# A change to a kernel

A Trainium2 kernel in Tile for eight cores. Each change is traced through the code before it is run; then its result is given, and at the end why.

## The inputs

From the reference program:

~~~python
D_MODEL = 1024
BATCH = 1
SEQ = 1024
DEPTH = 1
GRID_W = 64
CTX_LEN = 256
HEAD_DIM = 64
N_Q_HEADS = 8
N_KV_HEADS = 2
Q_PER_KV = N_Q_HEADS // N_KV_HEADS
ATTN_WIDTH = N_Q_HEADS * HEAD_DIM
KV_WIDTH = N_KV_HEADS * HEAD_DIM
WINDOW = 128
BLOCK = 128
ROPE_BASE = 10000.0
ROPE_PAIRS = HEAD_DIM // 4
CONV_WIDTH = D_MODEL // 2
CONV_K = 3
PEER_HEADS = 8
PEER_KEY_DIM = 256
PEER_N_KEYS = 128
PEER_N_EXPERTS = PEER_N_KEYS * PEER_N_KEYS
PEER_TOPK = 16
PEER_CHUNK = 128
N_MOD = 6
EPS = 1e-6
NEG_INF = -1e30
PROJ_SIZES = (ATTN_WIDTH, KV_WIDTH, KV_WIDTH, CONV_WIDTH, CONV_WIDTH, CONV_WIDTH, D_MODEL, D_MODEL)
PROJ_WIDTH = sum(PROJ_SIZES)
PROJ_SPLITS = tuple(int(s) for s in np.cumsum(PROJ_SIZES)[:-1])
KV_START = ATTN_WIDTH
KV_END = ATTN_WIDTH + 2 * KV_WIDTH
kernel_name = "hybrid_swa_shortconv_peer_dit_layer"
_drawn_inputs = setup_float32
def setup_float32(seed: int = 0) -> dict:
    key = jax.random.key(0)
    ks = jax.random.split(key, 19)
    def nrm(k, shape, s):
        return jax.random.normal(k, shape, jnp.float32) * s
    return {
        "x": nrm(ks[0], (BATCH, SEQ, D_MODEL), 1.0),
        "c": nrm(ks[1], (BATCH, D_MODEL), 1.0),
        "ctx": nrm(ks[2], (BATCH, CTX_LEN, D_MODEL), 1.0),
        "c_ctx": nrm(ks[3], (D_MODEL,), 1.0),
        "w_mod": nrm(ks[4], (DEPTH, D_MODEL, N_MOD * D_MODEL), D_MODEL ** -0.5),
        "b_mod": nrm(ks[5], (DEPTH, N_MOD * D_MODEL), 0.02),
        "norm1_g": 1.0 + nrm(ks[6], (DEPTH, D_MODEL), 0.02),
        "norm2_g": 1.0 + nrm(ks[7], (DEPTH, D_MODEL), 0.02),
        "w_in": nrm(ks[8], (DEPTH, D_MODEL, PROJ_WIDTH), D_MODEL ** -0.5),
        "attn_sink": nrm(ks[9], (DEPTH, N_Q_HEADS), 1.0),
        "conv_w": nrm(ks[10], (DEPTH, CONV_K, CONV_WIDTH), CONV_K ** -0.5),
        "w_attn_out": nrm(ks[11], (DEPTH, ATTN_WIDTH, D_MODEL), ATTN_WIDTH ** -0.5),
        "w_conv_out": nrm(ks[12], (DEPTH, CONV_WIDTH, D_MODEL), CONV_WIDTH ** -0.5),
        "w_mix_out": nrm(ks[13], (DEPTH, D_MODEL, D_MODEL), D_MODEL ** -0.5),
        "peer_w_q": nrm(ks[14], (DEPTH, D_MODEL, PEER_HEADS * PEER_KEY_DIM), D_MODEL ** -0.5),
        "peer_sub_keys": nrm(ks[15], (DEPTH, PEER_HEADS, 2, PEER_N_KEYS, PEER_KEY_DIM // 2),
                             (PEER_KEY_DIM // 2) ** -0.5),
        "peer_u": nrm(ks[16], (DEPTH, PEER_N_EXPERTS, D_MODEL), D_MODEL ** -0.5),
        "peer_v": nrm(ks[17], (DEPTH, PEER_N_EXPERTS, D_MODEL), 0.5),
        "final_g": 1.0 + nrm(ks[18], (D_MODEL,), 0.02),
    }
def setup_float32(seed=0):
    import zlib
    import numpy as np
    out = dict(_drawn_inputs(seed))
    spreads = {}
    factors = {'attn_sink': 8.0, 'final_g': 2.917}
    for name, (base, spread) in spreads.items():
        noise = np.random.default_rng([zlib.crc32(name.encode()), seed]).standard_normal(out[name].shape)
        drawn = base * np.exp(spread * noise) if base else spread * noise
        out[name] = jnp.asarray(drawn.astype(out[name].dtype))
    for name, factor in factors.items():
        out[name] = (out[name] * factor).astype(out[name].dtype)
    return out
def setup_inputs():
    return {k: jnp.asarray(v).astype(jnp.bfloat16) for k, v in setup_float32(0).items()}
~~~

## The kernel

This version passes the check below. Parts that the changes do not touch are left out, as marked.

~~~python
import numpy as np
import ml_dtypes
import concourse.bass as bass
from concourse import mybir
F32 = mybir.dt.float32
BF = mybir.dt.bfloat16
I32 = mybir.dt.int32
U32 = mybir.dt.uint32
ALU = mybir.AluOpType
ACT = mybir.ActivationFunctionType
AX = mybir.AxisListType
RG = [list(range(8))]
NEG = -1.0e30
def input_shard_spec():
    A = ("core_a", "core_b", "hbm")
    return {
        "w_mod": (None, None, A),
        "peer_v": (None, A, None),
    }
def _tables():
    pos = np.arange(-128, 1152)
    row = np.floor_divide(pos, 64).astype(np.float32)
# ... lines 23 to 60 left out
def kernel(tc, ins, outs):
    nc = tc.nc
    pid = nc.sync.partition_id()
    V, S, G, T = nc.vector, nc.scalar, nc.gpsimd, nc.tensor
# ... lines 65 to 69 left out
    def coll(dst, src, **kw):
        with tc.collective(replica_groups=RG, shared_outs=[dst], sems=1) as cc:
            (r,) = cc.sems
            inc = cc.remote_dma_broadcast_einops(dst, src, remote_sem=r, **kw)
            last["wait"] = cc.wait_inc(r, inc, acquire=[dst])
    x_d, w_in = ins["x"][0], ins["w_in"][0]
    with tc.sbuf_pool(name="P0", bufs=1) as P0:
        cst = P0.tile([128, 384], BF, name="cst")
        idf = P0.tile([128, 256], F32, name="idf")
        G.memset(idf[:, 128:256], 1.0)
        ident, perm, ones = cst[:, 0:128], cst[:, 128:256], cst[:, 256:384]
        vT = P0.tile([128, 92], F32, name="vT")
        modC = P0.tile([128, 48], F32, name="modC")
        a2 = P0.tile([128, 8], F32, name="a2")
        x2T = P0.tile([128, 8, 128], F32, name="x2T")
        h2d = P0.tile([128, 8, 88], BF, name="h2d")
        h2g = P0.tile([128, 8, 40], BF, name="h2g")
        nhalf = P0.tile([128, 8], F32, name="nhalf")
        iox = P0.tile([128, 128, 16], BF, name="iox")
        ioi = P0.tile([128, 512], I32, tag="ioi", name="ioi")
# ... lines 90 to 92 left out
        wqkv_xb = P0.tile([128, 16384], BF, tag="T1", name="wqkv_xb")
# ... lines 94 to 96 left out
        wc_wqp = P0.tile([128, 16384], BF, tag="wqv", name="wc_wqp")
        wc = [wc_wqp[:, 4096 * i:4096 * i + 4096].rearrange("p (k c) -> p k c", k=8) for i in range(3)]
        wqp = wc_wqp[:, 12288:16384].rearrange("p (k r g d) -> p k r g d", k=8, r=4, g=2)
        t14 = [P0.tile([128, 512], F32, tag=f"ur{i}", name=f"t{i}") for i in range(4)]
        ld = nc.sync.dma_start
        sl_ = nc.scalar.dma_start
        with tc.sbuf_pool(name="S1", bufs=1) as S1, tc.psum_pool(name="PS1", bufs=2) as PS1:
            def bk(name, tag, shape=(128, 512), dt=F32):
                return PS1.tile(list(shape), dt, tag=tag, bufs=1 if tag in ("tr", "op") else 2, name=name)
            hT = S1.tile([128, 8, 640], BF, name="hT")
            wao = S1.tile([128, 4, 1024], BF, name="wao")
            wco = S1.tile([128, 4, 1024], BF, name="wco")
            wga = S1.tile([128, 8, 1024], BF, name="wga")
            wgv = S1.tile([128, 8, 1024], BF, name="wgv")
            wm = S1.tile([128, 8, 768], BF, tag="mix", name="wm")
            xn = S1.tile([128, 5, 1024], BF, tag="xn", name="xn")
            tab = S1.tile([128, 1154], BF, name="tab")
            vecs = S1.tile([128, 128], BF, name="vecs")
            sinkb = S1.tile([128, 8], BF, name="sinkb")
            cvec = S1.tile([16, 128], BF, name="cvec")
# ... lines 117 to 137 left out
            ss = S1.tile([128, 5], F32, name="ss")
            var = S1.tile([128, 5], F32, name="var")
            rst = S1.tile([128, 5], F32, name="rst")
            junk = S1.tile([128, 1024], BF, tag="junk", name="junk")
            junk2 = S1.tile([128, 1024], BF, tag="junk2", name="junk2")
            col = {1: 0, 0: 1, 2: 2, 3: 3, 4: 4}
            def square(b, on_act):
                if on_act:
                    S.activation(junk[:], xb[:, b, :], ACT.Square, accum_out=ss[:, col[b]:col[b] + 1])
                else:
                    V.tensor_tensor_reduce(out=junk2[:], in0=xb[:, b, :], in1=xb[:, b, :], scale=1.0, scalar=0.0,
                                           op0=ALU.mult, op1=ALU.add, accum_out=ss[:, col[b]:col[b] + 1])
            def rstd(b0, b1):
                V.tensor_scalar(var[:, b0:b1], ss[:, b0:b1], 1.0 / 1024, 1e-6, op0=ALU.mult, op1=ALU.add)
                G.tensor_tensor(rst[:, b0:b1], var[:, b0:b1], nhalf[:, b0:b1], op=ALU.pow)
            tpc = bk("tpc", "p", (128, 16), BF)
            T.transpose(tpc[:], cvec[:], ident[0:16, 0:16])
            cT_ = S1.tile([128, 16], F32, name="cT_")
            V.tensor_copy(cT_[:], tpc[:])
            th = S1.tile([128, 16], F32, name="th")
            S.activation(th[:], cT_[:], ACT.Tanh, scale=0.5)
            sf = S1.tile([128, 16], F32, name="sf")
            V.scalar_tensor_tensor(sf[:], th[:], 1.0, cT_[:], op0=ALU.add, op1=ALU.mult)
            V.tensor_copy(idf[:, 0:128], ident)
            sil = S1.tile([128, 2, 8], BF, name="sil")
            V.tensor_scalar(sil[:].rearrange("p a b -> p (a b)"), sf[:], 0.5, None, op0=ALU.mult)
            def normed(b):
                V.tensor_scalar(xn[:, b, :], xb[:, b, :], rst[:, col[b]:col[b] + 1], None, op0=ALU.mult)
            def tblock(b, tag):
                tp = bk(f"tp{b}", tag, (128, 8, 128), BF)
                for k in range(8):
                    T.transpose(tp[:, k, :], xn[:, b, 128 * k:128 * k + 128], ident)
                return tp
            pm = bk("pm", "op", (128, 12))
            def mods(m0, m1):
                for m in range(m0, m1):
                    for k in range(8):
                        T.matmul(pm[:, 2 * m:2 * m + 2], wm[:, k, 128 * m:128 * m + 128], sil[:, :, k],
                                 start=(k == 0), stop=(k == 7))
            xTr = S1.tile([128, 8, 128], BF, name="xTr")
# ... lines 178 to 191 left out
            ms = S1.tile([128, 12], F32, name="ms")
# ... lines 193 to 195 left out
            mr = S1.tile([128, 8, 12], F32, name="mr")
# ... lines 197 to 202 left out
            ld(out=sinkb[:], in_=ins["attn_sink"][0][None, :].to_broadcast([128, 8]))
            for j, c0 in ((1, 1280), (2, 1792), (0, 768)):
                for q in range(2):
                    ld(out=wc[j][:, 4 * q:4 * q + 4, :], in_=wv[:, 4 * q:4 * q + 4, c0:c0 + 512])
            for q in range(4):
                for (w, c0) in ((wga, 2304), (wgv, 3328)):
                    ld(out=w[:, :, 256 * q:256 * q + 256], in_=wv[:, :, c0 + 256 * q:c0 + 256 * q + 256])
            ld(out=wao[:], in_=ins["w_attn_out"][0].rearrange("(k p) c -> p k c", p=128))
            ld(out=wco[:], in_=ins["w_conv_out"][0].rearrange("(k p) c -> p k c", p=128))
            wmix = S1.tile([128, 8, 1024], BF, tag="mix", name="wmix")
# ... lines 213 to 222 left out
            modX = S1.tile([128, 16], F32, name="modX")
            V.tensor_tensor(modX[:], mrv[:, 0:16, 1], vT[:, 0:16], op=ALU.add)
            a1 = S1.tile([128, 8], F32, name="a1")
            a1x = S1.tile([128, 8], F32, name="a1x")
            g1h = S1.tile([128, 8], F32, name="g1h")
            V.scalar_tensor_tensor(a1[:], modC[:, 8:16], 1.0, vT[:, 48:56], op0=ALU.add, op1=ALU.mult)
            V.scalar_tensor_tensor(a1x[:], modX[:, 8:16], 1.0, vT[:, 48:56], op0=ALU.add, op1=ALU.mult)
            for k in range(8):
                V.tensor_scalar(hT[:, k, 0:256], xnT[:, k, 0:256], a1[:, k:k + 1], modC[:, k:k + 1],
                                op0=ALU.mult, op1=ALU.add)
                S.activation(hT[:, k, 256:384], tp2[:, k, :], ACT.Identity, scale=a1[:, k:k + 1],
                             bias=modC[:, k:k + 1])
            square(3, True)
# ... lines 236 to 248 left out
            Vg = S1.tile([128, 5, 128], BF, name="Vg")
            def vproj(b):
                for k in range(8):
                    T.matmul(vp[b // 3][:, b % 3, :], hT[:, k, 128 * b:128 * b + 128], wqkv[:, k, 640:768],
                             start=(k == 0), stop=(k == 7))
            KT = S1.tile([128, 640], BF, name="KT")
            qT = S1.tile([128, 2, 512], BF, name="qT")
            for g in range(2):
                G.memset(qT[64 - 64 * g:128 - 64 * g, g, :], 0.0)
            kb = S1.tile([128, 384], BF, name="kb")
            qb = S1.tile([128, 512], BF, name="qb")
# ... lines 260 to 262 left out
            for r in range(4):
                for k in range(8):
                    T.matmul(qp[:, 128 * r:128 * r + 128], wqp[:, k, r].rearrange("p g d -> p (g d)"),
                             hT[:, k, 128:256], start=(k == 0), stop=(k == 7))
            S.activation(qb[:], qp, ACT.Copy, scale=0.125)
            ksw = bk("ksw", "p", (128, 384))
            T.matmul(ksw[:], perm, kb[:], start=True, stop=True)
# ... lines 270 to 277 left out
            for k in range(8):
                if k % 2:
                    S.activation(hT[:, k, 384:640], xnT[:, k, 384:640], ACT.Identity,
                                 scale=a1x[:, k:k + 1], bias=modX[:, k:k + 1])
                else:
                    V.tensor_scalar(hT[:, k, 384:640], xnT[:, k, 384:640], a1x[:, k:k + 1], modX[:, k:k + 1],
# ... lines 284 to 293 left out
            for g in range(2):
                sl = slice(64 * g, 64 * g + 64)
                V.tensor_tensor(qT[sl, g].rearrange("p (r t) -> p r t", r=4), t3[sl], t4[sl], op=ALU.add)
            V.scalar_tensor_tensor(a2[:], modC[:, 32:40], 1.0, vT[:, 56:64], op0=ALU.add, op1=ALU.mult)
# ... lines 298 to 305 left out
            z = S1.tile([128, 4, 130], F32, name="z")
            cv = S1.tile([128, 4, 128], F32, name="cv")
            cT = S1.tile([128, 4, 128], BF, name="cT")
            tgs, cvb = {}, {}
            def conv_in(c2, j):
                def run():
# ... lines 312 to 317 left out
                    if j == 1:
                        gcs = cvb["g"] = S1.tile([128, 2, 130], F32, tag="gcs", name=f"gcs{c2}")
                        S.copy(gcs[:], pt[:, :, 0:130])
                    else:
# ... lines 322 to 325 left out
                        for c in (2 * c2, 2 * c2 + 1):
                            CE = V
# ... lines 328 to 333 left out
            def conv_b(c2):
                def run():
                    pb = bk(f"pb{c2}", "p", (128, 2, 128))
                    for e in range(2):
                        c = 2 * c2 + e
                        for k in range(8):
                            T.matmul(pb[:, e, :], wc[0][:, k, 128 * c:128 * c + 128], hT[:, k, 128:256],
                                     start=(k == 0), stop=(k == 7))
                    V.tensor_tensor(cT[:, 2 * c2:2 * c2 + 2], pb[:], cv[:, 2 * c2:2 * c2 + 2], op=ALU.mult)
                return run
            def gate(q, nm):
                def run():
                    w = wga if nm == "a" else wgv
                    pgt = bk(f"pgt{nm}{q}", "p", (128, 2, 128))
                    for e in range(2):
                        c = 2 * q + e
                        for k in range(8):
                            T.matmul(pgt[:, e, :], w[:, k, 128 * c:128 * c + 128], hT[:, k, 128:256],
                                     start=(k == 0), stop=(k == 7))
                    if nm not in tgs:
                        tgs[nm] = S1.tile([128, 8, 128], BF, name=f"tg{nm}")
                    S.activation(tgs[nm][:, 2 * q:2 * q + 2, :], pgt[:], ACT.Tanh, scale=0.5)
                return run
            fill = [conv_in(0, 1), conv_in(0, 2), conv_in(1, 1), conv_in(1, 2), conv_b(0), conv_b(1)]
            fill += [gate(q, nm) for nm in ("a", "v") for q in range(4)]
            mx = S1.tile([128, 8], F32, name="mx")
            ngm = S1.tile([128, 8], F32, name="ngm")
            acc = S1.tile([128, 8], F32, name="acc")
            es = S1.tile([128, 8], F32, name="es")
            den = S1.tile([128, 8], F32, name="den")
            at = S1.tile([128, 8, 64], BF, name="at")
            sc_, Pt, PTt, opb = {}, {}, {}, {}
            PP = S1.tile([128, 6, 640], BF, tag="xn", name="PP")
            def scores(h):
# ... lines 368 to 377 left out
                P = Pt[h] = PP[:, h % 3, :]
                S.activation(P, sc[:, 0:640], ACT.Exp, bias=ngm[:, h:h + 1], accum_out=acc[:, h:h + 1])
            def probsT(h):
                tr = bk(f"tr{h}", "tr", (128, 5, 128), BF)
                for kt in range(5):
                    T.transpose(tr[:, kt, :], Pt[h][:, 128 * kt:128 * kt + 128], ident)
                PT = PTt[h] = PP[:, 3 + h % 3, :].rearrange("p (a b) -> p a b", a=5)
                if h % 2:
                    S.copy(PT, tr[:])
                else:
                    V.tensor_copy(PT, tr[:])
            def pv(h):
# ... lines 390 to 395 left out
                if r == 3:
                    d4 = slice(4 * g, 4 * g + 4)
                    V.tensor_tensor(es[:, d4], sinkb[:, d4], ngm[:, d4], op=ALU.add)
                    S.activation(es[:, d4], es[:, d4], ACT.Exp)
# ... lines 400 to 413 left out
            def branch(q, nm):
                w, src, tt = (wao, atT, tgs["a"]) if nm == "a" else (wco, cT, tgs["v"])
                py = bk(f"py{nm}{q}", "p", (128, 4, 128))
                for e in range(4):
                    c = 4 * q + e
                    for k in range(4):
                        T.matmul(py[:, e, :], w[:, k, 128 * c:128 * c + 128], src[:, k, :],
                                 start=(k == 0), stop=(k == 3))
                t5 = t14[(nm == "v") * 2 + q][:]
                V.scalar_tensor_tensor(t5, tt[:, 4 * q:4 * q + 4].rearrange("p a t -> p (a t)"), 1.0,
                                       py[:].rearrange("p a t -> p (a t)"), op0=ALU.add, op1=ALU.mult)
                tms[nm, q] = t5
            mg = S1.tile([128, 8, 128], BF, name="mg")
            def merge(q):
                V.tensor_tensor(mg[:, 4 * q:4 * q + 4, :].rearrange("p a t -> p (a t)"), tms["a", q], tms["v", q],
                                op=ALU.add)
# ... lines 430 to 435 left out
            atT = S1.tile([128, 4, 128], BF, name="atT")
# ... lines 437 to 445 left out
            UT = P0.tile([128, 16, 8, 128], BF, tag="T1", name="UT")
            wq = P0.tile([128, 8, 2048], BF, tag="wqv", name="wq")
# ... lines 448 to 451 left out
            def load_u(i):
                if i < 8:
                    u = UT[:, i].rearrange("p k d -> p (k d)")
                else:
                    u = P0.tile([128, 1024], BF, tag=f"ur{i % 4}", name=f"ur{i}")[:]
                if 8 <= i < 12:
                    V.tensor_copy(u[0:1, 0:1], hrep[0:1, 0:1])
                ld(out=u, in_=uv[bass.ds(pid, 1), i].rearrange("a p d -> (a p) d"))
                return u
            def load_wq(q):
                ld(out=wq[:, :, 256 * q:256 * q + 256], in_=wqv[:, :, 256 * q:256 * q + 256])
# ... lines 463 to 474 left out
            def turn_u(i):
                if i % 2 == 0:
                    tus[i] = bk(f"tus{i}", "s", (128, 2, 8, 128), BF)
                for k in range(8):
                    T.transpose(tus[i - i % 2][:, i % 2, k, :], us[i][:, 128 * k:128 * k + 128], ident)
            def put_u(i):
                (V.tensor_copy if i == 5 else S.copy)(UT[:, i], tus[i - i % 2][:, i % 2])
# ... lines 482 to 485 left out
            sq = S1.tile([128, 8, 128], BF, tag="junk", name="sq")
            for c in range(8):
# ... lines 488 to 491 left out
                if c % 2:
                    S.activation(sq[:, c - 1:c + 1, :], x2T[:, c - 1:c + 1, :], ACT.Square)
            turn_u(2)
            ps_ = bk("pss", "tr", (128, 1))
            for c in range(8):
                T.matmul(ps_[:], sq[:, c, :], ones[:, 0:1], start=(c == 0), stop=(c == 7))
            tks = []
            for q2 in range(2):
# ... lines 500 to 503 left out
            var2 = S1.tile([128, 1], F32, name="var2")
            rs2 = S1.tile([128, 1], F32, name="rs2")
# ... lines 506 to 510 left out
            dg = S1.tile([128, 128], F32, name="dg")
# ... lines 512 to 517 left out
            h2n = S1.tile([128, 8, 128], BF, tag="junk2", name="h2n")
# ... lines 519 to 521 left out
            for (dst, t0, t1) in ((h2d, 0, 88), (h2g, 88, 128)):
                for c in range(8):
                    if c in (0, 1, 2):
                        S.activation(dst[:, c, :], h2n[:, c, t0:t1], ACT.Identity, scale=a2[:, c:c + 1],
                                     bias=modC[:, 24 + c:25 + c])
                    else:
# ... lines 528 to 532 left out
        with tc.sbuf_pool(name="S2", bufs=1, reuse_waits="tile") as S2, \
# ... lines 534 to 536 left out
            def bank(name, shape=(128, 512), dt=F32):
                return PS.tile(list(shape), dt, tag="p", name=name)
            h2a = S2.tile([128, 8, 8, 88], BF, tag="h2a", name="h2a")
            qhT = S2.tile([128, 16, 128], BF, tag="qhT", name="qhT")
            SC = S2.tile([128, 16, 128], F32, tag="sc", name="SC")
            AWh = S2.tile([128, 2, 8, 16, 32], BF, name="AWh")
            AW2 = S2.tile([128, 8, 16, 24], BF, name="AW2")
            sel = S2.tile([128, 520], BF, name="sel")
            Gr = [S2.tile([128, 8, 512], BF, name=f"Gr{i}") for i in range(2)]
            Gs = [S2.tile([128, 128, 32], BF, tag=f"Gs{i}", name=f"Gs{i}") for i in range(2)]
            coll(h2a[:].rearrange("p r k t -> p r (k t)"), h2d[:].rearrange("p k t -> p (k t)"),
                 repeat="R p f -> S p R f")
            def trans_u(i, u):
                tu = bank(f"tu{i}", (128, 8, 128), BF)
                for k in range(8):
                    T.transpose(tu[:, k, :], u[:, 128 * k:128 * k + 128], ident)
                S.copy(UT[:, i], tu[:])
            pqs = {}
            def query(q, e0=0, e1=4):
                if e0 == 0:
                    pqs[q] = bank(f"pq{q}", (128, 4, 128))
                pq = pqs[q]
                for (src, t0, t1) in ((h2d, 0, 88), (h2g, 88, 128)):
                    for e in range(e0, e1):
                        c = 4 * q + e
                        for k in range(8):
                            T.matmul(pq[:, e, t0:t1], wq[:, k, 128 * c:128 * c + 128], src[:, k, :],
                                     start=(k == 0), stop=(k == 7))
                if e1 == 4:
                    S.copy(qhT[:, 4 * q:4 * q + 4, :], pq[:])
            def score(q):
                psc = bank(f"psc{q}", (128, 512))
                for e in range(4):
                    c = 4 * q + e
                    T.matmul(psc[:, 128 * e:128 * e + 128], qhT[:, c, :], keysT[:, c, :], start=True, stop=True)
                V.scalar_tensor_tensor(SC[:, 4 * q:4 * q + 4, :].rearrange("p a b -> p (a b)").bitcast(I32),
                                       psc[:].bitcast(I32), -128, ioi[:], op0=ALU.bitwise_and, op1=ALU.bitwise_or)
            def topk_all(kx):
                v16 = S2.tile([128, 16, 16], F32, name="v16")
                cand = S2.tile([128, 8, 50], F32, name="cand")
                idb = S2.tile([128, 8, 50], I32, name="idb")
                i1 = S2.tile([128, 8, 16], I32, name="i1")
                j2 = S2.tile([128, 8, 16], I32, name="j2")
                best = S2.tile([128, 8, 16], F32, name="best")
# ... lines 581 to 593 left out
                    def pair(dst, s1, s2, op):
                        if na == 1:
                            V.tensor_tensor(dst[:, :, off:off + n], s1[:, :, a0:a0 + 1].to_broadcast([128, 8, nb]),
                                            s2[:, :, 0:nb], op=op)
                        elif nb == 1:
                            V.tensor_tensor(dst[:, :, off:off + n], s1[:, :, a0:a0 + na],
                                            s2[:, :, 0:1].to_broadcast([128, 8, na]), op=op)
                        else:
                            V.tensor_tensor(dst[:, :, off:off + n].rearrange("p h (a b) -> p h a b", a=na),
                                            s1[:, :, a0:a0 + na, None].to_broadcast([128, 8, na, nb]),
                                            s2[:, :, None, 0:nb].to_broadcast([128, 8, na, nb]), op=op)
# ... lines 605 to 617 left out
                bx = S2.tile([128, 4, 128], I32, tag="bx", name="bx")
# ... lines 619 to 625 left out
                ex = S2.tile([128, 8, 16], F32, name="ex")
                V.tensor_tensor(ex[:], bv, bv[:, :, 0:1].to_broadcast([128, 8, 16]), op=ALU.subtract)
                S.activation(ex[:], ex[:], ACT.Exp)
                sm = S2.tile([128, 8], F32, name="sm")
# ... lines 630 to 633 left out
            kx = S2.tile([128, 4, 128], BF, name="kx")
            eidx = S2.tile([128, 128], I32, name="eidx")
            IX = S2.tile([128, 32], U32, name="IX")
            IXA = S2.tile([128, 8], U32, name="IXA")
            aX = S2.tile([128, 16, 8], BF, name="aX")
            ehl = S2.tile([128, 2, 128], BF, name="ehl")
            hrepA = S2.tile([128, 1024], BF, name="hrepA")
            aP = S2.tile([128, 40], F32, name="aP")
            aQ = S2.tile([128, 128], F32, name="aQ")
            hrep = S2.tile([128, 1024], BF, name="hrep")
            kT = S2.tile([128, 4, 128], BF, name="kT")
            RR = S2.tile([128, 2, 128, 16], BF, tag="sc", name="RR")
            R = [RR[:, i] for i in range(2)]
            L = [S2.tile([128, 8, 16, 16], BF, tag=f"kl{i}", name=f"L{i}") for i in range(2)]
            A8 = S2.tile([128, 8, 16], BF, name="A8")
            B16 = S2.tile([128, 16, 16], BF, name="B16")
            def keys_T():
                pk = bank("pk", (128, 4, 128), BF)
                for e in range(4):
                    T.transpose(pk[:, e, :], kx[:, e, :], ident)
                V.tensor_copy(kT[:], pk[:])
            def onehot(qt, u2):
                b = u2
                t0 = 32 * qt + 16 * u2
                def kc_(e, n):
                    return kT[:, e, None, t0:t0 + 16].to_broadcast([128, n, 16])
                V.tensor_tensor(A8[:], iox[:, 0:8, :], kc_(0, 8), op=ALU.is_equal)
                V.tensor_tensor(A8[:], A8[:], kc_(3, 8), op=ALU.mult)
                V.tensor_tensor(B16[:], iox[:, 0:16, :], kc_(1, 16), op=ALU.is_equal)
                V.tensor_tensor(L[b][:], A8[:, :, None, :].to_broadcast([128, 8, 16, 16]),
                                B16[:, None, :, :].to_broadcast([128, 8, 16, 16]), op=ALU.mult)
                V.tensor_tensor(R[b], iox[:], kc_(2, 128), op=ALU.is_equal)
            def gmat(qt, u2):
                b = u2
                Lv = L[b][:].rearrange("p a b t -> p (a b) t")
                for f in range(4):
                    pG = bank(f"pG{qt}{u2}{f}", (128, 4, 128))
                    for e in range(4):
                        t = 4 * f + e
                        T.matmul(pG[:, e, :], R[b][:, :, t], Lv[:, :, t], start=True, stop=True)
                    c0 = 16 * u2 + 4 * f
                    S.copy(Gs[qt % 2][:, :, c0:c0 + 4], pG[:].rearrange("p t i -> p i t"))
                if u2 == 1:
                    coll(Gr[qt % 2][:], Gs[qt % 2][:].rearrange("p (s i) t -> p s (i t)", s=8),
                         rearrange="R P S F -> S P R F")
            def gate_w(qt):
                if qt == 2:
                    gv = Gr[0][:].rearrange("p r (i t) -> p r i t", i=16)
                    for e in range(2):
                        V.tensor_tensor(gv[:, 4 * e:4 * e + 4, :, 0:24], gv[:, 4 * e:4 * e + 4, :, 0:24],
                                        AW2[:, 4 * e:4 * e + 4], op=ALU.mult)
                    return
                dst = AWh[:, qt].rearrange("p r i t -> p (r i t)")
                src = Gr[qt % 2][:].rearrange("p r f -> p (r f)")
                for e in range(2):
                    V.tensor_tensor(dst[:, 2048 * e:2048 * e + 2048], dst[:, 2048 * e:2048 * e + 2048],
                                    src[:, 2048 * e:2048 * e + 2048], op=ALU.mult)
            def act(g, i):
                if g == 0:
                    pa = bank(f"pa0_{i}", (128, 2, 8, 32))
                    rhs = [h2a[:, :, k, 0:64].rearrange("p r (q t) -> p q r t", q=2) for k in range(8)]
                    dst = AWh[:, :, :, i, :].rearrange("p q r t -> p (q r) t")
                    src = pa[:].rearrange("p q r t -> p (q r) t")
                else:
                    pa = bank(f"pa2_{i}", (128, 8, 24))
                    rhs = [h2a[:, :, k, 64:88] for k in range(8)]
                    dst, src = AW2[:, :, i, :], pa[:]
                for k in range(8):
                    T.matmul(pa[:], UT[:, i, k, :], rhs[k], start=(k == 0), stop=(k == 7))
                S.activation(dst, src, ACT.Gelu)
            def gather_setup():
                for s4 in range(4):
                    V.tensor_copy(IX[32 * s4:32 * s4 + 32, :].bitcast(I32), eidx[96:128, 32 * s4:32 * s4 + 32])
                e2 = S2.tile([128, 2, 128], I32, name="e2")
                V.tensor_scalar(e2[:, 0, :], eidx[:], 0x3F80, None, op0=ALU.bitwise_and)
                V.tensor_scalar(e2[:, 1, :], eidx[:], 0x7F, None, op0=ALU.bitwise_and)
                V.tensor_copy(ehl[:], e2[:])
            def gather_rows():
                pix = bank("pix", (128, 8))
                for g in range(16):
                    for e in range(2):
                        T.matmul(pix[:], sel[64:96, 120 - 8 * g:248 - 8 * g], ehl[64:96, e, 8 * g:8 * g + 8],
                                 start=(g + e == 0), stop=(g == 15 and e == 1))
                V.tensor_copy(IXA[:].bitcast(I32), pix[:])
            def h2_rows(n, src, a, t, dst):
                hr = S2.tile([128, 8, a, t], BF, tag="hr" + n, name=f"hr{n}")
                V.tensor_copy(hr[:], src.to_broadcast([128, 8, a, t]))
                ph = bank(f"ph{n}", (128, 8, 128), BF)
                for k in range(8):
                    T.transpose(ph[:, k, :], hr[:, k].rearrange("p a t -> p (a t)"), ident)
                V.tensor_copy(dst[:], ph[:].rearrange("p k d -> p (k d)"))
            ge = S2.tile([128, 2, 1024], BF, tag="qhT", name="ge")
            gbs = {}
            def gather(j):
                if j < 2:
                    gb = ge[:, j, :]
                elif j < 6:
                    gb = P0.tile([128, 1024], BF, tag=f"ur{j - 2}", name=f"ge{j}")[:]
                else:
                    gb = UT[:, (j - 6) % 16].rearrange("p k d -> p (k d)")
                gbs[j] = gb
                ix = IXA[:, j:j + 1] if j < 8 else IX[:, j - 8:j - 7]
                gi = G.indirect_dma_start(gb, None, ins["peer_u"][0], bass.IndirectOffsetOnAxis(ix, 0))
                if j >= 6:
                    tc.add_manual_dep(gi.ins, last["g1"].ins.name,
                                      mybir.DependencyInfo(mybir.DependencyClass.NoSync,
                                                           mybir.DependencyReason.DATA),
                                      reason="gathers behind the weight exchange")
            def dot(j):
                gb = gbs[j]
                h = hrepA if j < 8 else hrep
                if j % 3 == 0:
                    V.tensor_tensor_reduce(out=gb, in0=gb, in1=h[:], scale=1.0, scalar=0.0,
                                           op0=ALU.mult, op1=ALU.add, accum_out=aP[:, j:j + 1])
                else:
                    V.tensor_tensor(gb, gb, h[:], op=ALU.mult)
                    S.activation(gb, gb, ACT.Copy, accum_out=aP[:, j:j + 1])
            def gather_end_A():
                S.activation(aP[:, 0:8], aP[:, 0:8], ACT.Gelu)
                dot(8)
                dot(9)
                V.tensor_tensor(aX[:], sel[:, 504:520, None].to_broadcast([128, 16, 8]),
                                aP[:, None, 0:8].to_broadcast([128, 16, 8]), op=ALU.mult)
            def gather_back_A():
                pbk = bank("pbk", (128, 128))
                T.matmul(pbk[:], sel[:, 248:376], aX[:].rearrange("p a b -> p (a b)"), start=True, stop=False)
                T.matmul(pbk[:], sel[:, 376:504], ones, start=False, stop=True)
                return lambda: V.tensor_tensor(kx[64:96, 3, :], kx[64:96, 3, :], pbk[64:96, :], op=ALU.mult)
            def gather_end():
                S.activation(aP[:, 8:40], aP[:, 8:40], ACT.Gelu)
                for s4 in range(4):
                    V.tensor_copy(aQ[96:128, 32 * s4:32 * s4 + 32], aP[32 * s4:32 * s4 + 32, 8:40])
                V.tensor_tensor(kx[96:128, 3, :], kx[96:128, 3, :], aQ[96:128, :], op=ALU.mult)
            def gather_T(t0):
                pk3 = bank(f"pk{t0}", (128, 32), BF)
                T.transpose(pk3[:], kx[t0:t0 + 32, 3, :], ident[t0:t0 + 32, t0:t0 + 32])
                return lambda: V.tensor_copy(kT[:, 3, t0:t0 + 32], pk3[:])
            query(0)
            h2_rows("B", h2g[:, :, None, 8:40], 4, 32, hrep)
            query(1)
            h2_rows("A", h2g[:, :, None, 0:8], 16, 8, hrepA)
            for i in (6, 7):
                trans_u(i, us[i])
            for q in range(4, 8):
                V.tensor_copy(wq[0:1, 0, 256 * q:256 * q + 1], hrep[0:1, 0:1])
                load_wq(q)
            us += [load_u(i) for i in range(8, 12)]
            V.tensor_copy(sel[0:1, 0:1], hrep[0:1, 0:1])
            ld(out=sel[:], in_=sel_d[:, :])
            fgb = S2.tile([128, 1024], BF, tag="hrB", name="fgb")
            ld(out=fgb[0:64, :], in_=ins["final_g"][:][None, :].to_broadcast([64, 1024]))
            def tu_next(i):
                if i < 16:
                    trans_u(i, us[i])
                    if 12 <= i + 4 < 16:
                        us.append(load_u(i + 4))
            for i in range(2):
                act(0, i)
            query(2)
            score(0)
            score(1)
            query(3)
            score(2)
            score(3)
            topk_all(kx)
            gather_setup()
            def weights(n):
                gmat(n // 2, n % 2)
                if n < 3:
                    onehot((n + 2) // 2, n % 2)
                if n == 3:
                    gate_w(0)
                    dot(0)
                    gate_w(1)
            for i in range(2, 16):
                if i == 11:
                    order.__exit__(None, None, None)
                    order = tc.manual_schedule(engines={mybir.EngineType.PE, mybir.EngineType.DVE,
                                                        mybir.EngineType.Activation})
                    order.__enter__()
                act(0, i)
                tu_next(i + 6 if i < 7 else 13 + (i - 7) // 2 if i % 2 else 16)
                if i == 11:
                    keys_T()
                    onehot(0, 0)
                    gather_rows()
                    onehot(0, 1)
                    for j in range(2):
                        gather(j)
                if i >= 13:
                    weights(i - 13)
            vt = P0.tile([128, 16, 1024], BF, tag="wqv", name="vt")
            vv = ins["peer_v"][0].rearrange("(i p) d -> p i d", p=128)
            for q in range(8):
                ld(out=vt[:, 2 * q:2 * q + 2, :], in_=vv[:, 2 * q:2 * q + 2, :])
            for j in range(2, 6):
                gather(j)
            marks = {3: 3, 7: 4}
            for i in range(16):
                act(2, i)
                if i in marks:
                    weights(marks[i])
                    if i == 3:
                        last["g1"] = last["wait"]
                if i >= 9:
                    gather(i - 3)
            Os = [P0.tile([128, 1024], BF, tag=f"ur{i}", name=f"Os{i}") for i in range(4)]
            OrT = S2.tile([128, 8, 8, 88], BF, tag="h2a", name="OrT")[:].rearrange("p a b c -> p (a b c)")
            OrT = OrT[:, 0:4096].rearrange("p (a f) -> p a f", a=4)
            Or = [OrT[:, i] for i in range(4)]
            outv = outs[0][0].rearrange("(r t) d -> t r d", r=8)
            tg2 = S2.tile([32, 512], F32, name="tg2")
            def var_group(o, nt, parts):
                p3 = bank(f"p3{o}", (nt, 1))
                for c in range(8):
                    T.matmul(p3[:], parts["sq"][:, c, :], ones[:, 0:1], start=(c == 0), stop=(c == 7))
                r3 = parts["r3"] = S2.tile([64, 2], F32, tag="r3", name=f"r3{o}")
                V.tensor_scalar(r3[0:nt, 0:1], p3[:], 1.0 / 1024, 1e-6, op0=ALU.mult, op1=ALU.add)
                G.tensor_tensor(r3[0:nt, 1:2], r3[0:nt, 0:1], nhalf[0:nt, 0:1], op=ALU.pow)
            def finish_group(o, nt, parts):
                r3 = parts["r3"]
                ob = P0.tile([128, 1024], BF, tag="ioi", name=f"ob{o}")
                if o == 96:
                    for v in (slice(0, 256), slice(256, 512)):
                        V.tensor_scalar(ob[0:nt, v], parts["tg"][0:nt, v], r3[0:nt, 1:2], None, op0=ALU.mult)
                        S.activation(ob[0:nt, v.start + 512:v.stop + 512], tg2[0:nt, v], ACT.Copy,
                                     scale=r3[0:nt, 1:2])
                else:
                    S.activation(ob[0:nt, 0:512], parts["tg"][0:nt, :], ACT.Copy, scale=r3[0:nt, 1:2])
                    V.scalar_tensor_tensor(ob[0:nt, 512:1024], parts["tf1"][:], r3[0:nt, 1:2], fgb[0:nt, 512:1024],
                                           op0=ALU.mult, op1=ALU.mult)
                orr = Ob[0:nt, o // 32 % 4 // 2]
                if o == 96:
                    hv = [slice(c0, c0 + 256) for c0 in (0, 512, 256, 768)]
                    qs = [nc.sync, nc.scalar] * 2
                    with tc.collective(replica_groups=RG, shared_outs=[orr[:, :, v] for v in hv], sems=4) as cc:
                        incs = [cc.remote_dma_broadcast_einops(orr[:, :, v], ob[0:nt, v], remote_sem=r,
                                                               repeat="R p f -> S p R f")
                                for v, r in zip(hv, cc.sems)]
                        for v, r, inc in zip(hv, cc.sems, incs):
                            cc.wait_inc(r, inc, acquire=[orr[:, :, v]])
                    for v, q in zip(hv, qs):
                        q.dma_start(out=outv[o:o + nt, :, v], in_=orr[:, :, v])
                    return
                coll(orr, ob[0:nt, :], repeat="R p f -> S p R f")
                ld(out=outv[o:o + nt], in_=orr)
            def summed(o, nt, dp, parts):
                orv = Or[dp][:, 0:16 * nt].rearrange("p (r e t) -> p r e t", r=8, e=2)
                if o == 96 and dp == 3:
                    pr = bank(f"pr{o}_{dp}", (128, 2, nt))
                    T.matmul(pr[:], idf[:, 0:128], x2T[:, 6:8, o:o + nt], start=True, stop=False)
                    for r in range(8):
                        T.matmul(pr[:], ident, orv[:, r], start=False, stop=(r == 7))
                    S.activation(parts["sq"][:, 6:8, :], pr[:], ACT.Square)
                    V.tensor_copy(parts["xf"][:, 6:8, :], pr[:])
                    return
                else:
                    pr = S2.tile([128, 2, nt], F32, tag=f"pr{o}{dp % 2}", name=f"pr{o}_{dp}")
                    V.tensor_reduce(pr[:], orv.rearrange("p r e t -> p e t r"), axis=AX.X, op=ALU.add)
                xv = parts["xf"][:, 2 * dp:2 * dp + 2, :]
                V.tensor_tensor(xv, x2T[:, 2 * dp:2 * dp + 2, o:o + nt], pr[:], op=ALU.add)
                V.tensor_tensor(parts["sq"][:, 2 * dp:2 * dp + 2, :], xv, xv, op=ALU.mult)
            def turned(o, nt, dp, parts):
                if dp % 2 == 0:
                    parts[f"tf{dp // 2}"] = bank(f"tf{o}{dp}", (nt, 512), BF)
                tf = parts[f"tf{dp // 2}"]
                for e in range(2):
                    c = 2 * dp + e
                    T.transpose(tf[:, 128 * (c % 4):128 * (c % 4) + 128], parts["xf"][:, c, :], ident)
                if dp == 1:
                    parts["tg"] = S2.tile([128, 512], F32, tag="bx", name=f"tg{o}")
                    V.tensor_tensor(parts["tg"][0:nt, :], tf[:], fgb[0:nt, 0:512], op=ALU.mult)
            grv = [Gr[i][:].rearrange("p r (i t) -> p r i t", i=16) for i in range(2)]
            size = {0: 64, 64: 32, 96: 32}
            parts = {o: {"sq": S2.tile([128, 8, nt], BF, tag=f"sq3{o}", name=f"sq3{o}"),
                         "xf": S2.tile([128, 8, nt], BF, tag=f"xf{o}", name=f"xf{o}")} for o, nt in size.items()}
            def vmul(o, dc):
                nt = size[o]
                osv = Os[dc // 2][:, 0:16 * nt].rearrange("p (r e t) -> p r e t", r=8, e=2)[:, :, dc % 2, :]
                if o == 0:
                    po = bank(f"po{o}_{dc}", (128, 16, 32))[:]
                    rhs = [AWh[:, :, :, i, :].rearrange("p q r t -> p (q r) t") for i in range(16)]
                    dst = osv.rearrange("p r (q t) -> p q r t", q=2)
                    src = po.rearrange("p (q r) t -> p q r t", q=2)
                else:
                    po = bank(f"po{o}_{dc}", (128, 8, 32))[:]
                    rhs = [grv[o // 32 % 2][:, :, i, :] for i in range(16)]
                    dst, src = osv, po
                for i in range(16):
                    T.matmul(po, vt[:, i, 128 * dc:128 * dc + 128], rhs[i], start=(i == 0), stop=(i == 15))
                if (o, dc) == (96, 7):
                    V.tensor_scalar(dst, src, modC[:, 40 + dc:41 + dc], None, op0=ALU.mult)
                else:
                    S.activation(dst, src, ACT.Copy, scale=modC[:, 40 + dc:41 + dc])
            def send(o, dp):
                n = 16 * size[o]
                coll(Or[dp][:, 0:n].rearrange("p (r f) -> p r f", r=8),
                     Os[dp][:, 0:n].rearrange("p (r f) -> p r f", r=8), rearrange="R P S F -> S P R F")
            def pair(o, dp):
                vmul(o, 2 * dp)
                vmul(o, 2 * dp + 1)
            def sum_(o, dp):
                summed(o, size[o], dp, parts[o])
            def turn(o, dps):
                for dp in dps:
                    turned(o, size[o], dp, parts[o])
            def var_(o):
                var_group(o, size[o], parts[o])
            def finish(o):
                finish_group(o, size[o], parts[o])
            for j in range(1, 8):
                dot(j)
                if j == 4:
                    V.tensor_copy(OrT[0:1, 0, 0:1], kx[0:1, 3, 0:1])
            gather_end_A()
            nj = 10
            for dp in range(4):
                for e in range(2):
                    c = 2 * dp + e
                    vmul(0, c)
                    back = None
                    if c == 1:
                        back = gather_back_A()
                    if c == 2:
                        back = gather_T(64)
                    if c == 4:
                        gmat(2, 1)
                    n = (4, 4, 4, 4, 4, 4, 4, 2)[c]
                    for j in range(nj, nj + n):
                        if j >= 13:
                            gather(j)
                        dot(j)
                    nj += n
                    if back:
                        back()
                    if c == 2:
                        onehot(2, 1)
                    if c == 4:
                        sum_(0, 0)
                    if c == 5:
                        gate_w(2)
                    if c == 7:
                        gather_end()
                        sum_(0, 1)
                send(0, dp)
            order.__exit__(None, None, None)
            Ob = P0.tile([128, 2, 8, 1024], BF, tag="T1", name="Ob")
            with tc.manual_schedule():
                pair(64, 0)
                send(64, 0)
                gather_T(96)()
                onehot(3, 0)
                onehot(3, 1)
                for dp in range(2, 4):
                    sum_(0, dp)
                pair(64, 1)
                send(64, 1)
                gmat(3, 0)
                vmul(64, 4)
                gmat(3, 1)
                vmul(64, 5)
                turn(0, range(4))
                var_(0)
                send(64, 2)
                finish(0)
                sum_(64, 0)
                sum_(64, 1)
                pair(64, 3)
                send(64, 3)
                sum_(64, 2)
                pair(96, 0)
                send(96, 0)
                sum_(64, 3)
                pair(96, 1)
                turn(64, range(4))
                var_(64)
                send(96, 1)
                finish(64)
                sum_(96, 0)
                pair(96, 2)
                send(96, 2)
                sum_(96, 1)
                vmul(96, 6)
                sum_(96, 2)
                vmul(96, 7)
                send(96, 3)
                turn(96, range(3))
                sum_(96, 3)
                var_(96)
                turn(96, [3])
                V.tensor_tensor(tg2[:], parts[96]["tf1"][:], fgb[0:32, 512:1024], op=ALU.mult)
                finish(96)
~~~

## The check

Each version is built for the chip and then run in the instruction-level simulator with its race detector on. The run must end, and the outputs must be finite and agree with the reference within bounds. A version can fail by a data race, a semaphore race, a deadlock, NaN or inf, wrong values, a read of memory that it has not written, or a refusal by the build. The simulator fills memory that was never written with NaN and refuses most reads of bytes that still belong to an earlier tile. Tile gives a tile its slot at its first write; tiles of one tag take their slots in the order in which the code first writes them, while other ready work may be reordered; a deadlock over slots is found when the kernel is built.

## Change 1, to the kernel above

~~~diff
--- before.py
+++ after.py
@@ -884,7 +884,7 @@
                     T.matmul(pr[:], idf[:, 0:128], x2T[:, 6:8, o:o + nt], start=True, stop=False)
                     for r in range(8):
                         T.matmul(pr[:], ident, orv[:, r], start=False, stop=(r == 7))
-                    S.activation(parts["sq"][:, 6:8, :], pr[:], ACT.Square)
+                    V.tensor_tensor(parts["sq"][:, 6:8, :], pr[:], pr[:], op=ALU.mult)
                     V.tensor_copy(parts["xf"][:, 6:8, :], pr[:])
                     return
                 else:
~~~

### Trace

1. The diff has one hunk, in `summed`, on the branch `if o == 96 and dp == 3`. It replaces `S.activation(parts["sq"][:, 6:8, :], pr[:], ACT.Square)` with `V.tensor_tensor(parts["sq"][:, 6:8, :], pr[:], pr[:], op=ALU.mult)`. Touched: the PSUM tile `pr` of shape (128, 2, 32) F32, tag "p", and the BF tile `sq396` in SBUF, columns 6 to 7. No tag, shape, semaphore or index changes; the engine goes from ScalarE to VectorE.

2. When the branch runs. `sum_(96, dp)` is called with dp = 0, 1, 2 and then 3. For dp 0 to 2 the else branch makes `pr` an S2 tile in SBUF, as `S2.tile([128, 2, nt], F32, tag=f"pr{o}{dp % 2}", ...)`. Only the last call, `sum_(96, 3)`, makes `pr = bank(f"pr{o}_{dp}", (128, 2, nt))`. The function `bank` returns `PS.tile(list(shape), dt, tag="p", name=name)`. The line creating PS is left out, but its tiles receive `T.matmul` outputs, and the Trainium skill says TensorE writes to PSUM only. So `pr` is in PSUM here: 2 x 32 x 4 = 256 bytes per partition, in one bank.

3. Operands of the new instruction. in0 is `pr[:]` and in1 is `pr[:]`, both tensor inputs from PSUM; neither is a `[P, 1]` pointer scalar. Is that legal for VectorE? The Trainium skill's PSUM page states that a VectorE instruction may take at most one tensor input from PSUM; given two, trn2 reads the second as zeros and reports no error. Pointer scalars and the two MATCH_VALUE_LOAD pairs are excepted, and `tensor_tensor` is none of these. The page makes no exception for two inputs naming the same address.

4. Does any other printed line show two PSUM inputs on VectorE? `conv_b` multiplies `pb[:]` (PSUM) by `cv` (SBUF). `branch` takes `tt` from `tgs` (SBUF) and `py` (PSUM). `turned` multiplies `tf[:]` (PSUM) by `fgb` (SBUF). `score` takes `psc` (PSUM) and `ioi` (SBUF). `gather_back_A` takes `kx` (SBUF) and `pbk` (PSUM). The `tg2` product takes `tf1` (PSUM) and `fgb`. The else branch squares `xv, xv`, but `xv` is a slice of `parts["xf"]` in SBUF. Each has one PSUM input at most; the new line alone has two.

5. Effect if it ran as on the chip: in1 reads zero, the product is 0, and `sq[:, 6:8, :]` becomes 0 for all 32 tokens. `var_(96)` then sums eight chunks through `T.matmul(p3[:], parts["sq"][:, c, :], ones[:, 0:1], ...)`; chunks 6 and 7 contribute nothing. The mean square would be near 6/8 of its value and `r3[0:nt, 1:2]` about 1.15 times too large, so rows 96 to 127 would be about 15 per cent off, finite. Without such modelling, the product is pr squared, and the values are right.

6. Which comes first: a refusal or the values? The check lists an operand that the hardware rules do not allow as a build refusal. The page says of the chip that no error is reported; it does not state whether the builder tests the rule. The violation is visible statically, since both operands' memory is known when the instruction is made, and the build precedes any run.

7. Remaining places: ordering. Would moving the square race? `with tc.manual_schedule():` holds here. The square now precedes `V.tensor_copy(parts["xf"][:, 6:8, :], pr[:])` on the same VectorE queue, so the two reads of one bank no longer come from two engines. The matmuls write `pr` before the square and tile dependencies supply that wait. `var_(96)` reads `sq` after it by a tracked RAW dependency. In program order `sum_(96, 3)` precedes `var_(96)` and then `turn(96, [3])`, so no wait cycle appears.

8. Remaining places: dtype and output. The output is BF in SBUF, so the 4-byte rule for PSUM writes does not apply. The shapes agree at (128, 2, 32) on all three operands. The SBUF quadrant hazard needs two SBUF inputs, and there are none. `sq396` is still written in full: columns 0 to 5 by the else branch for dp 0 to 2, columns 6 to 7 here. Space is unchanged.

9. Weighing. Races, deadlock and unwritten reads are closed by steps 7 and 8. The one fault is the two PSUM tensor inputs of step 3, on the only call that reaches the branch, certain on every schedule. A static operand rule is met before any value is produced, so the forecast is a refusal by the build. Second is wrong values in the last 32 rows of each core, if the rule is modelled only as zeros; a pass would require that neither the build nor the simulator heeds the rule.

Verdict before the run: the build refuses it (chance of passing: 10 in 100).

### Result

The version was refused by the build.

~~~text
AssertionError: tensor_tensor: in0 and in1 cannot both be in PSUM; an instruction reads at most one non-scalar input from PSUM (copy one to SBUF first)
~~~

## Trying a fix

Step 3 found this fault. The message's in0 and in1 are the two `pr[:]` operands of the new square in `summed`. Copying `pr` into `xf` first lets VectorE square two SBUF operands, as the else branch does with `xv`.

~~~diff
--- before.py
+++ after.py
@@ -885,6 +885,6 @@
                     for r in range(8):
                         T.matmul(pr[:], ident, orv[:, r], start=False, stop=(r == 7))
-                    V.tensor_tensor(parts["sq"][:, 6:8, :], pr[:], pr[:], op=ALU.mult)
                     V.tensor_copy(parts["xf"][:, 6:8, :], pr[:])
+                    V.tensor_tensor(parts["sq"][:, 6:8, :], parts["xf"][:, 6:8, :], parts["xf"][:, 6:8, :], op=ALU.mult)
                     return
                 else:
~~~

The square has no PSUM input left, and the copy has one, so the assertion cannot fire. Tile orders the square after the copy and `var_(96)` after the square. Both inputs start in the same quadrant. No tile or space is added. Squaring BF values adds a rounding to columns 6 and 7, the one that columns 0 to 5 already carry, so the bounds should hold. Chance of passing: 96 in 100.

The patched version passed the check.

The run confirms that the builder accepts the copy and the square in this order and that the values stay within the bounds; the patched version was not run on a chip. The patch cures the fault and keeps the square on VectorE. It gives up squaring the F32 sums: columns 6 and 7 are now squared after rounding to BF. The square now waits for the copy.

## Why change 1 failed

The rule that decides the case comes from the Trainium skill's PSUM page: a VectorE instruction may take at most one tensor input from PSUM. Naming the same bytes twice earns no exception.

Before the change, `S.activation(parts["sq"][:, 6:8, :], pr[:], ACT.Square)` protected this branch, since it forms the square from a single input. The `V.tensor_copy` after it also reads one PSUM tensor.

On a chip. The build refuses this version, so no program exists and nothing reaches a chip.

The trace in hindsight. Step 3 decided it, and step 2 placed `pr` in PSUM. The PS line is left out, so the placement rested on the `T.matmul` writes; the message confirms it.

One statement is false: step 6 says that the check lists an operand that the hardware rules do not allow as a build refusal, but the check names only "a refusal by the build" and lists no operand rule. The forecast does not fall with it, since the message shows that the builder tests this rule, a point that step 6 otherwise left open.

In step 5 the square root of 8/6 is 1.155, so "about 1.15" holds. The wrong values named second in step 9 were not run. The patched version has no source for them, because its square reads `xf` in SBUF and only the copy, with its one input, reads `pr`.

To carry over. When a square moves from a one-input activation to `V.tensor_tensor(x, x)`, check which memory `x` is in on each branch: a PSUM tile given as both inputs breaks the one-PSUM-input rule, as two different PSUM tiles do, though the same form on an SBUF tile is accepted.
